# Early load of round 1's first expert weight into the idle `k.h` buffer, with round 1 unrolled on the sync and tensor engines

A Trainium2 kernel in raw Bass, reviewed for correctness before it was run.

## The reference

~~~python
import jax, jax.numpy as jnp
from jax import lax
import numpy as np
D_MODEL = 1024
BATCH = 1
SEQ = 256
DEPTH = 2
DEC_BATCH = 8
DEC_SEQ = 1
PAST_LEN = 2048
PAGE_SIZE = 128
N_MIXERS = 2
N_RET_LAYERS = (DEPTH + 1) // 2
N_GLA_LAYERS = DEPTH // 2
RET_HEADS = 4
RET_DK = D_MODEL // RET_HEADS
RET_DV = 2 * RET_DK
RET_CHUNK = 64
ROPE_BASE = 10000.0
GLA_HEADS = 4
GLA_DK = D_MODEL // (2 * GLA_HEADS)
GLA_DV = D_MODEL // GLA_HEADS
GLA_RANK = 16
GLA_TAU = 16.0
GLA_CHUNK = 16
N_EXPERTS = 64
TOP_K = 8
N_GROUPS = 8
TOPK_GROUPS = 4
D_EXPERT = D_MODEL // 4
D_SHARED = D_EXPERT
ROUTED_SCALE = 2.5
MOE_BLOCK = 128
EPS = 1e-6
kernel_name = "hybrid_retnet_gla_moe_adaln_step"
def rmsnorm(x, g):
    xf = x.astype(jnp.float32)
    y = xf * lax.rsqrt(jnp.mean(xf * xf, axis=-1, keepdims=True) + EPS)
    return (y * g.astype(jnp.float32)).astype(x.dtype)
def modulate(x, g, shift, scale):
    return rmsnorm(x, g) * (1 + scale[:, None, :]) + shift[:, None, :]
def rotary(x, pos):
    half = x.shape[-1] // 2
    inv = ROPE_BASE ** (-jnp.arange(half, dtype=jnp.float32) / half)
    ang = pos.astype(jnp.float32)[:, None] * inv[None, :]
    cos = jnp.cos(ang)[None, :, None, :]
    sin = jnp.sin(ang)[None, :, None, :]
    xf = x.astype(jnp.float32)
    x1, x2 = xf[..., :half], xf[..., half:]
    return jnp.concatenate([x1 * cos - x2 * sin, x1 * sin + x2 * cos], axis=-1)
def pad_time(x, tp):
    return jnp.pad(x, [(0, 0), (0, tp - x.shape[1])] + [(0, 0)] * (x.ndim - 2))
def to_chunks(x, L):
    B, Tp, H, d = x.shape
    return x.reshape(B, Tp // L, L, H, d).transpose(1, 0, 3, 2, 4)
def from_chunks(o, T):
    nC, B, H, L, d = o.shape
    return o.transpose(1, 0, 3, 2, 4).reshape(B, nC * L, H, d)[:, :T]
def retention_chunked(q, k, v, log_gamma, S0):
    T = q.shape[1]
    L = min(RET_CHUNK, T)
    tp = -(-T // L) * L
    valid = jnp.arange(tp) < T
    log_a = jnp.where(valid[:, None], log_gamma[None, :], 0.0)
    cum = jnp.cumsum(log_a.reshape(tp // L, L, -1).transpose(0, 2, 1), axis=-1)
    qc, kc, vc = (to_chunks(pad_time(a, tp), L) for a in (q, k, v))
    causal = jnp.tril(jnp.ones((L, L), dtype=bool))
    def step(S, inp):
        qb, kb, vb, cb = inp
        dec = jnp.exp(jnp.where(causal, cb[:, :, None] - cb[:, None, :], -jnp.inf))
        att = jnp.einsum('bhid,bhjd->bhij', qb, kb) * dec[None]
        o = (jnp.einsum('bhij,bhjv->bhiv', att, vb)
             + jnp.einsum('bhid,bhdv->bhiv', qb * jnp.exp(cb)[..., None], S))
        tot = cb[:, -1]
        kd = kb * jnp.exp(tot[:, None] - cb)[..., None]
        S = jnp.exp(tot)[:, None, None] * S + jnp.einsum('bhjd,bhjv->bhdv', kd, vb)
        return S, o
    S, oc = lax.scan(step, S0.astype(jnp.float32), (qc, kc, vc, cum))
    return from_chunks(oc, T), S
def gla_chunked(q, k, v, log_a, S0):
    T = q.shape[1]
    L = min(GLA_CHUNK, T)
    tp = -(-T // L) * L
    qc, kc, vc, ac = (to_chunks(pad_time(a, tp), L) for a in (q, k, v, log_a))
    cum = jnp.cumsum(ac, axis=3)
    causal = jnp.tril(jnp.ones((L, L), dtype=bool))
    def step(S, inp):
        qb, kb, vb, cb = inp
        qe = qb * jnp.exp(cb)
        ke = kb * jnp.exp(-cb)
        att = jnp.where(causal, jnp.einsum('bhid,bhjd->bhij', qe, ke), 0.0)
        o = jnp.einsum('bhij,bhjv->bhiv', att, vb) + jnp.einsum('bhid,bhdv->bhiv', qe, S)
        tot = cb[:, :, -1:, :]
        kd = kb * jnp.exp(tot - cb)
        S = jnp.exp(tot)[:, :, 0, :, None] * S + jnp.einsum('bhjd,bhjv->bhdv', kd, vb)
        return S, o
    S, oc = lax.scan(step, S0.astype(jnp.float32), (qc, kc, vc, cum))
    return from_chunks(oc, T), S
def retention_mixer(h, pos, S0, w_in, norm_g, w_out):
    B, T, _ = h.shape
    nqk, nv = RET_HEADS * RET_DK, RET_HEADS * RET_DV
    proj = h @ w_in
    q, k, v, g = jnp.split(proj, [nqk, 2 * nqk, 2 * nqk + nv], axis=-1)
    q = rotary(q.reshape(B, T, RET_HEADS, RET_DK), pos)
    k = rotary(k.reshape(B, T, RET_HEADS, RET_DK), pos) * (RET_DK ** -0.5)
    v = v.reshape(B, T, RET_HEADS, RET_DV).astype(jnp.float32)
    log_gamma = jnp.log1p(-jnp.power(2.0, -5.0 - jnp.arange(RET_HEADS, dtype=jnp.float32)))
    o, S = retention_chunked(q, k, v, log_gamma, S0)
    mu = jnp.mean(o, axis=-1, keepdims=True)
    var = jnp.mean(jnp.square(o - mu), axis=-1, keepdims=True)
    o = (o - mu) * lax.rsqrt(var + EPS) * norm_g.reshape(RET_HEADS, RET_DV).astype(jnp.float32)
    o = o.reshape(B, T, nv).astype(h.dtype) * jax.nn.silu(g)
    return o @ w_out, S.astype(S0.dtype)
def gla_mixer(h, S0, w_in, w_a1, w_a2, b_a, norm_g, w_out):
    B, T, _ = h.shape
    nqk, nv = GLA_HEADS * GLA_DK, GLA_HEADS * GLA_DV
    proj = h @ w_in
    q, k, v, r = jnp.split(proj, [nqk, 2 * nqk, 2 * nqk + nv], axis=-1)
    q = q.reshape(B, T, GLA_HEADS, GLA_DK).astype(jnp.float32) * (GLA_DK ** -0.5)
    k = k.reshape(B, T, GLA_HEADS, GLA_DK).astype(jnp.float32)
    v = v.reshape(B, T, GLA_HEADS, GLA_DV).astype(jnp.float32)
    z = ((h @ w_a1) @ w_a2 + b_a).astype(jnp.float32)
    log_a = (jax.nn.log_sigmoid(z) / GLA_TAU).reshape(B, T, GLA_HEADS, GLA_DK)
    o, S = gla_chunked(q, k, v, log_a, S0)
    o = o * lax.rsqrt(jnp.mean(o * o, axis=-1, keepdims=True) + EPS)
    o = o * norm_g.reshape(GLA_HEADS, GLA_DV).astype(jnp.float32)
    o = o.reshape(B, T, nv).astype(h.dtype) * jax.nn.silu(r)
    return o @ w_out, S.astype(S0.dtype)
def swiglu(x, wg, wu, wd):
    return (jax.nn.silu(x @ wg) * (x @ wu)) @ wd
def moe_ffn(h, w_router, router_bias, w_gate, w_up, w_down, ws_gate, ws_up, ws_down):
    Bsz, T, D = h.shape
    x = h.reshape(-1, D)
    N = x.shape[0]
    scores = jax.nn.sigmoid((x @ w_router).astype(jnp.float32))
    biased = scores + router_bias.astype(jnp.float32)
    grp_score = lax.top_k(biased.reshape(N, N_GROUPS, -1), 2)[0].sum(-1)
    _, top_g = lax.top_k(grp_score, TOPK_GROUPS)
    gmask = jnp.any(top_g[..., None] == jnp.arange(N_GROUPS)[None, None, :], axis=1)
    emask = jnp.repeat(gmask, N_EXPERTS // N_GROUPS, axis=1)
    _, idx = lax.top_k(jnp.where(emask, biased, -jnp.inf), TOP_K)
    wsel = jnp.take_along_axis(scores, idx, axis=1)
    wsel = wsel / jnp.sum(wsel, axis=-1, keepdims=True) * ROUTED_SCALE
    NK = N * TOP_K
    e_flat = idx.reshape(-1)
    tok_flat = jnp.repeat(jnp.arange(N), TOP_K)
    w_flat = wsel.reshape(-1)
    order = jnp.argsort(e_flat)
    e_s, tok_s, w_s = e_flat[order], tok_flat[order], w_flat[order]
    counts = jnp.bincount(e_flat, length=N_EXPERTS)
    padded = (counts + MOE_BLOCK - 1) // MOE_BLOCK * MOE_BLOCK
    start = jnp.cumsum(counts) - counts
    pend = jnp.cumsum(padded)
    pstart = pend - padded
    dest = pstart[e_s] + jnp.arange(NK) - start[e_s]
    cap = -(-(NK + N_EXPERTS * (MOE_BLOCK - 1)) // MOE_BLOCK) * MOE_BLOCK
    nb = cap // MOE_BLOCK
    xbuf = jnp.zeros((cap, D), x.dtype).at[dest].set(x[tok_s])
    block_expert = jnp.minimum(
        jnp.searchsorted(pend, jnp.arange(nb) * MOE_BLOCK, side='right'), N_EXPERTS - 1)
    def expert_block(args):
        xb, e = args
        return swiglu(xb, w_gate[e], w_up[e], w_down[e])
    ybuf = lax.map(expert_block, (xbuf.reshape(nb, MOE_BLOCK, D), block_expert)).reshape(cap, D)
    routed = jnp.zeros_like(x).at[tok_s].add(ybuf[dest] * w_s[:, None].astype(x.dtype))
    shared = swiglu(x, ws_gate, ws_up, ws_down)
    return (routed + shared).reshape(Bsz, T, D)
def trunk(x, c, pos0, s_ret, s_gla,
          ret_w_in, ret_norm_g, ret_w_out,
          gla_w_in, gla_w_a1, gla_w_a2, gla_b_a, gla_norm_g, gla_w_out,
          ada_w, ada_b, norm_mix_g, norm_ffn_g,
          moe_w_router, moe_router_bias, moe_w_gate, moe_w_up, moe_w_down,
          sh_w_gate, sh_w_up, sh_w_down, final_norm_g):
    T = x.shape[1]
    pos = pos0 + jnp.arange(T, dtype=jnp.int32)
    new_ret, new_gla = [], []
    for i in range(DEPTH):
        mod = jax.nn.silu(c) @ ada_w[i] + ada_b[i]
        sh1, sc1, g1, sh2, sc2, g2 = jnp.split(mod, 6, axis=-1)
        h = modulate(x, norm_mix_g[i], sh1, sc1)
        j = i // N_MIXERS
        if i % N_MIXERS == 0:
            m, S = retention_mixer(h, pos, s_ret[j], ret_w_in[j], ret_norm_g[j], ret_w_out[j])
            new_ret.append(S)
        else:
            m, S = gla_mixer(h, s_gla[j], gla_w_in[j], gla_w_a1[j], gla_w_a2[j],
                             gla_b_a[j], gla_norm_g[j], gla_w_out[j])
            new_gla.append(S)
        x = x + g1[:, None, :] * m
        h = modulate(x, norm_ffn_g[i], sh2, sc2)
        f = moe_ffn(h, moe_w_router[i], moe_router_bias[i], moe_w_gate[i], moe_w_up[i],
                    moe_w_down[i], sh_w_gate[i], sh_w_up[i], sh_w_down[i])
        x = x + g2[:, None, :] * f
    return rmsnorm(x, final_norm_g), jnp.stack(new_ret), jnp.stack(new_gla)
def setup_inputs(seed: int = 0) -> dict:
    key = jax.random.key(seed)
    ks = iter(jax.random.split(key, 40))
    def nrm(shape, scale):
        return jax.random.normal(next(ks), shape, jnp.float32) * scale
    def gain(shape):
        return 1.0 + nrm(shape, 0.02)
    D = D_MODEL
    ret_w = 2 * RET_HEADS * RET_DK + 2 * RET_HEADS * RET_DV
    gla_w = 2 * GLA_HEADS * GLA_DK + 2 * GLA_HEADS * GLA_DV
    return {
        "x_prompt": nrm((BATCH, SEQ, D), 1.0),
        "x_sample": nrm((DEC_BATCH, DEC_SEQ, D), 1.0),
        "state_ret": nrm((N_RET_LAYERS, DEC_BATCH, RET_HEADS, RET_DK, RET_DV), 0.1),
        "state_gla": nrm((N_GLA_LAYERS, DEC_BATCH, GLA_HEADS, GLA_DK, GLA_DV), 0.1),
        "c_prompt": nrm((BATCH, D), 1.0),
        "c_sample": nrm((DEC_BATCH, D), 1.0),
        "ret_w_in": nrm((N_RET_LAYERS, D, ret_w), D ** -0.5),
        "ret_norm_g": gain((N_RET_LAYERS, RET_HEADS * RET_DV)),
        "ret_w_out": nrm((N_RET_LAYERS, RET_HEADS * RET_DV, D), (RET_HEADS * RET_DV) ** -0.5),
        "gla_w_in": nrm((N_GLA_LAYERS, D, gla_w), D ** -0.5),
        "gla_w_a1": nrm((N_GLA_LAYERS, D, GLA_RANK), D ** -0.5),
        "gla_w_a2": nrm((N_GLA_LAYERS, GLA_RANK, GLA_HEADS * GLA_DK), GLA_RANK ** -0.5),
        "gla_b_a": nrm((N_GLA_LAYERS, GLA_HEADS * GLA_DK), 0.1),
        "gla_norm_g": gain((N_GLA_LAYERS, GLA_HEADS * GLA_DV)),
        "gla_w_out": nrm((N_GLA_LAYERS, GLA_HEADS * GLA_DV, D), (GLA_HEADS * GLA_DV) ** -0.5),
        "ada_w": nrm((DEPTH, D, 6 * D), 0.5 * D ** -0.5),
        "ada_b": nrm((DEPTH, 6 * D), 0.02),
        "norm_mix_g": gain((DEPTH, D)),
        "norm_ffn_g": gain((DEPTH, D)),
        "moe_w_router": nrm((DEPTH, D, N_EXPERTS), D ** -0.5),
        "moe_router_bias": nrm((DEPTH, N_EXPERTS), 0.01),
        "moe_w_gate": nrm((DEPTH, N_EXPERTS, D, D_EXPERT), D ** -0.5),
        "moe_w_up": nrm((DEPTH, N_EXPERTS, D, D_EXPERT), D ** -0.5),
        "moe_w_down": nrm((DEPTH, N_EXPERTS, D_EXPERT, D), D_EXPERT ** -0.5),
        "sh_w_gate": nrm((DEPTH, D, D_SHARED), D ** -0.5),
        "sh_w_up": nrm((DEPTH, D, D_SHARED), D ** -0.5),
        "sh_w_down": nrm((DEPTH, D_SHARED, D), D_SHARED ** -0.5),
        "final_norm_g": gain((D,)),
    }
def reference(x_prompt, x_sample, state_ret, state_gla, c_prompt, c_sample,
              ret_w_in, ret_norm_g, ret_w_out,
              gla_w_in, gla_w_a1, gla_w_a2, gla_b_a, gla_norm_g, gla_w_out,
              ada_w, ada_b, norm_mix_g, norm_ffn_g,
              moe_w_router, moe_router_bias, moe_w_gate, moe_w_up, moe_w_down,
              sh_w_gate, sh_w_up, sh_w_down, final_norm_g):
    weights = (ret_w_in, ret_norm_g, ret_w_out,
               gla_w_in, gla_w_a1, gla_w_a2, gla_b_a, gla_norm_g, gla_w_out,
               ada_w, ada_b, norm_mix_g, norm_ffn_g,
               moe_w_router, moe_router_bias, moe_w_gate, moe_w_up, moe_w_down,
               sh_w_gate, sh_w_up, sh_w_down, final_norm_g)
    b = x_prompt.shape[0]
    s_ret0 = jnp.zeros((N_RET_LAYERS, b, RET_HEADS, RET_DK, RET_DV), state_ret.dtype)
    s_gla0 = jnp.zeros((N_GLA_LAYERS, b, GLA_HEADS, GLA_DK, GLA_DV), state_gla.dtype)
    y_prompt, ret_prompt, gla_prompt = trunk(x_prompt, c_prompt, 0, s_ret0, s_gla0, *weights)
    y_sample, ret_sample, gla_sample = trunk(x_sample, c_sample, PAST_LEN, state_ret, state_gla,
                                             *weights)
    return (y_prompt, y_sample, ret_prompt, gla_prompt, ret_sample, gla_sample)
_drawn_inputs = setup_inputs
def setup_inputs(seed=0):
    import zlib
    import numpy as np
    out = dict(_drawn_inputs(seed))
    spreads = {}
    factors = {'ret_norm_g': 2.702, 'gla_norm_g': 5.946, 'final_norm_g': 3.088}
    for name, (base, spread) in spreads.items():
        noise = np.random.default_rng([zlib.crc32(name.encode()), seed]).standard_normal(out[name].shape)
        drawn = base * np.exp(spread * noise) if base else spread * noise
        out[name] = __import__('jax').numpy.asarray(drawn.astype(out[name].dtype))
    for name, factor in factors.items():
        out[name] = (out[name] * factor).astype(out[name].dtype)
    return out
~~~

## The kernel before

This version passed the check below.

Parts that the change does not touch are left out, as marked.

~~~python
import concourse.bass as bass
import numpy as np
from concourse import mybir
from contextlib import ExitStack
F32 = mybir.dt.float32
BF16 = mybir.dt.bfloat16
I32 = mybir.dt.int32
ALU = mybir.AluOpType
ACT = mybir.ActivationFunctionType
AX = mybir.AxisListType
P = 128
D = 1024
DC = D // P
TP = 256
NS = 8
T = TP + NS
NCOND = 1 + NS
DEPTH = 2
PAST = 2048
EPS = 1e-6
RH, RDK, RDV = 4, 256, 512
GH, GDK, GDV = 4, 128, 256
RANK = 16
TAU = 16.0
NE, TOPK, NG, TOPG = 64, 8, 8, 4
DE = D // 4
FC = DE // P
SCALE = 2.5
CAP = 64
XB = (T * TOPK - 1) // CAP
XPAIRS = (XB + 1) // 2
assert XB % 2 == 0
TT = 3
TOKENS = [(0, P), (P, P), (TP, NS)]
COPY, COPIES = 32, 96
EW = P + 6
EW4 = P + 12
IDX = 500
ABSENT = 2 * NS + TP
ROUTER = (DC + 1) * NE
RING = 12
SLOT = 2048
EPI = 4
ROUNDS = NE // EPI
HEAVY = 12
HEAVY_TILE = [(0, 0, 64), (1, 64, 32), (2, 96, 32)]
HEAVY_BLOCKS = [(0, 0), (0, 32), (1, 64), (2, 96)]
LIGHT_BLOCKS = [(e, 32 * e) for e in range(EPI)]
TAB = {}
# ... lines 50 to 55 left out
TABW = _at
def tables():
# ... lines 58 to 81 left out
    put("gtri", np.tile((g[None, :] < g[:, None]).reshape(1, -1), (P, 1)))
    put("iota", np.tile(np.arange(NE + 1)[None], (P, 1)))
# ... lines 84 to 86 left out
GAMMA = [float(1.0 - 2.0 ** (-5.0 - h)) for h in range(RH)]
# ... lines 88 to 96 left out
def build(nc, inp, out):
    ctx = ExitStack()
    with ctx:
        k = Core()
        k.nc, k.inp, k.out = nc, inp, out
        def sb(name, cols, dt=F32, parts=P):
            return ctx.enter_context(nc.sbuf_tensor(name, [parts, cols], dt))
        k.persistent = [nc.alloc_semaphore(name=n) for n in
                        [f"ring_full{s}" for s in range(RING)] + [f"ring_free{s}" for s in range(RING)]
                        + ["vector_step"]]
        k.stored = {n: nc.alloc_semaphore(name=n) for n in
                    ["state_stored"] + [f"sample_state_stored{b}" for b in range(8)]}
        k.gathered = [[nc.alloc_semaphore(name=f"moe{layer}_{n}") for n in ("rows_gathered", "extra_rows_gathered")]
                      for layer in range(DEPTH)]
        k.router = [nc.alloc_semaphore(name=f"moe{layer}_router_loaded") for layer in range(DEPTH)]
        k.mine = []
        k.pending = None
        k.sem = lambda name: k.mine.append(nc.alloc_semaphore(name=name)) or k.mine[-1]
# ... lines 115 to 129 left out
        k.h_rows = [nc.dram_tensor(f"h_rows{layer}", (ABSENT, D), F32, kind="Internal").ap() for layer in range(DEPTH)]
        k.condT = sb("condT", DC * 32)[:, :].rearrange("p (c s) -> p c s", c=DC)
        k.ps = ctx.enter_context(nc.psum_tensor("ps", [P, 8, 512], F32))
# ... lines 133 to 159 left out
def release_semaphores(k, old):
    for s in old:
        k.nc.release_semaphore(s)
# ... lines 163 to 210 left out
FIRST = 2
FILL = [7, 11]
SUM_BANK = 2
ROUND = [(n, 2 * p + e) for p in range(EPI // 2) for n in ("moe_w_gate", "moe_w_up") for e in range(2)]\
    + [("moe_w_down", e) for e in range(EPI)]
PLACE = {ne: i for i, ne in enumerate(ROUND)}
LIGHT_ROUND = [(n, e) for n in ("moe_w_gate", "moe_w_up", "moe_w_down") for e in range(EPI)]
LIGHT_PLACE = {ne: i for i, ne in enumerate(LIGHT_ROUND)}
ROWS = "(p k) n -> {} k n"
def slot(k, n, inner):
    s = n % RING
    return k.ring[:, s * SLOT:(s + 1) * SLOT].rearrange("p (k n) -> p k n", n=inner)
def load_until(k, sp, last):
    while k.issued < min(last, len(k.plan)):
        n = k.issued
        src = k.plan[n][1]
        if n >= RING:
            sp.wait_ge(k.ring_free[n % RING], n // RING)
        sp.dma_start(slot(k, n, src.shape[2]), src).then_inc(k.ring_full[n % RING], 16)
        k.issued += 1
def load_router(k, sp, layer):
# ... lines 232 to 238 left out
def wait_slot(k, pe, n):
    pe.wait_ge(k.ring_full[n % RING], 16 * (n // RING + 1))
def wait_used(k, eng, n):
    eng.wait_ge(k.ring_free[n % RING], n // RING + 1)
# ... lines 243 to 432 left out
IN_ORDER = [4, 5, 6, 7] + list(range(8, 16)) + [0, 1, 2, 3]
CONDITION_AFTER = {1: 2, 3: 3, 5: 4, 7: 5}
SAMPLES_HEAD_AT = {9: 0, 10: 1, 11: 2, 12: 3}
UNITS_FROM = {12: 0, 13: 2, 14: 4, 15: 6, 16: 8, 17: 11, 18: 14, 19: 17, 20: 20, 21: 23, 22: 26, 23: 29, 24: 32}
STATES_AT = {t: range((UNITS_FROM[t] + 1) // 2, (UNITS_FROM[t + 1] + 1) // 2) for t in range(12, 24)}
READS_MID = {16: [0]}
READS_AT = {16: [1], 18: [2], 19: [3], 20: [4], 22: [5], 23: [6]}
LATE = 6
OUT_HALF = 4
LATE_BANK = 2
def retention(k):
# ... lines 444 to 500 left out
    UNITS = 2 * len(states)
# ... lines 502 to 509 left out
    with nc.Block() as block:
# ... lines 511 to 988 left out
        def _(pool):
# ... lines 990 to 993 left out
            for i in range(len(states)):
# ... lines 995 to 998 left out
                pool.dma_start(out["ret_sample"][0, b, 2 * pair:2 * pair + 2].rearrange("h (c p) n -> p (h c) n", p=P),
                               slot(k, states[i], 512)).then_inc(s_ldb[i % 8], 16)
                if i >= 3:
                    free(i - 3)
# ... lines 1003 to 1014 left out
GLA_ORDER = [2, 3, 4, 5, 6, 7, 0, 1, 8, 9, 10, 11]
GLA_FIRST, GLA_MID, GLA_LATE = 8, 9, 10
GLA_MID_BANK = 5
GLA_STATES_AT = {6: 0, 7: 1, 8: 2, 9: 3}
GLA_SAMPLES_AT = [[0, 1], [2, 3, 4], [5, 6, 7], []]
GLA_READS_MID = [[], [1], [4], [7]]
GLA_READS_END = [[0], [2, 3], [5, 6], []]
GLA_OUT_BANK = [0, 1, 2, 4, 5, 6, 3, 7]
def gla(k, behind):
# ... lines 1024 to 1092 left out
    RET_STORED, RET_SAMPLES_STORED = 16 * 2 * RH, 16 * 2
# ... lines 1094 to 1098 left out
    with nc.Block() as block:
# ... lines 1100 to 1110 left out
        def _(pool):
# ... lines 1112 to 1121 left out
            def store_samples(i):
                pool.wait_ge(s_new, 2 * GH * (i + 1))
                pool.dma_start(out["gla_sample"][0, 2 * i:2 * i + 2].rearrange("b h p n -> p (b h) n"),
                               slot(k, states[i], GDV)).then_inc(s_stb[i], 16)
            store_prompt(0)
            store_samples(0)
# ... lines 1128 to 1667 left out
def final(k, behind):
# ... lines 1669 to 1675 left out
    n_gain = k.stage["final_gain"]
    gain = slot(k, n_gain, D)[:, 0, :]
    with nc.Block() as block:
        @block.scalar
        def _(act):
# ... lines 1681 to 1719 left out
                for half in range(2):
                    cols = slice(half * 512, (half + 1) * 512)
                    sp.wait_ge(s_half, 2 * t + half + 1)
                    sp.dma_start(out["y_prompt"][0, t * P:(t + 1) * P, cols], y[:, t, cols]).then_inc(s_st, 16)
            sp.wait_ge(s_st, 16 * 5)
def experts(k, layer):
    nc, inp = k.nc, k.inp
    sc = k.scratch
    at = [0]
    def area(cols):
        at[0] += cols
        assert at[0] <= k.size, at[0]
        return sc[:, at[0] - cols:at[0]]
    tag = f"moe{layer}"
    old = retire_semaphores(k)
    PAIRS = EPI // 2
    LAST = ROUNDS - 1
    RANKED = NE - EPI
    def tiles(r):
        return {HEAVY: PAIRS + 1, LAST - 1: 1, LAST: 1}.get(r, PAIRS) if isinstance(r, int) else PAIRS
    def light(r):
        return tiles(r) == 1
    def done_tiles(r, late):
        return sum(tiles(q) for q in range(r)) if isinstance(r, int) else PAIRS * r + late
    def own_done(r):
        return sum(min(tiles(q), PAIRS) for q in range(r + 1)) if isinstance(r, int) else PAIRS * r + PAIRS
    spare = k.h.rearrange("p c t -> p (c t)")
    xg = area(PAIRS * DC * P).rearrange("p (b c n) -> p b c n", b=PAIRS, c=DC)
    xtok = area(PAIRS * D).rearrange("p (b d) -> p b d", b=PAIRS)
    hot = area(TT * EPI * CAP // 2).bitcast(BF16).rearrange("p (t e s) -> p t e s", t=TT, e=EPI)
    eye_w = area(PAIRS * TT * EW // 2).bitcast(BF16).rearrange("p (b t n) -> p b t n", b=PAIRS, t=TT)
    slot_area = area((PAIRS + 1) * T // 2)
    slot_token = slot_area.bitcast(BF16).rearrange("p (b t) -> p b t", b=PAIRS + 1)
    last_token = slot_area[:, 0:T]
    xg_of = lambda p: xg[:, p] if p < PAIRS else spare[:, 0:D].rearrange("p (c n) -> p c n", c=DC)
    xtok_of = lambda p: xtok[:, p] if p < PAIRS else spare[:, D:2 * D]
    sh_silu = sc[:, at[0]:at[0] + FC * T].rearrange("p (m t) -> p m t", m=FC)
    sh_hid = sc[:, at[0] + FC * T:at[0] + 2 * FC * T].rearrange("p (m t) -> p m t", m=FC)
    silu = area((PAIRS + 1) * DE).rearrange("p (b f) -> p b f", b=PAIRS + 1)
    hid = area((PAIRS + 1) * DE).rearrange("p (b f) -> p b f", b=PAIRS + 1)
    hid_t = area((PAIRS + 1) * DE).rearrange("p (b m s) -> p b m s", b=PAIRS + 1, m=FC)
    hot4 = area(TT * P // 2).bitcast(BF16).rearrange("p (t s) -> p t s", t=TT)
    eye_w4 = area(TT * EW4 // 2 + 1).bitcast(BF16)[:, 0:TT * EW4].rearrange("p (t n) -> p t n", t=TT)
    own4 = area(TT * 12).rearrange("p (t n) -> p t n", t=TT)
    third_parts = k.tab[:, 0:3 * D // 2].bitcast(BF16).rearrange("p (s d) -> p s d", s=3)
    assert TAB["decay"][1] >= 3 * D // 2
    row_area = area(PAIRS * 3 * D // 2)
    row_parts = row_area.bitcast(BF16).rearrange("p (b s d) -> p b s d", b=PAIRS, s=3)
    parts_of = lambda p: row_parts[:, p] if p < PAIRS else third_parts
    token_rows = row_area.rearrange("p (t d) -> p t d", t=TT)
    last_rows = row_area[:, 0:D]
    rest = area(2 * 512).rearrange("p (b n) -> p b n", b=2)
    acc = area(DC * T).rearrange("p (c t) -> p c t", c=DC)
    w_parts = area(TT * NE * 3 // 2).bitcast(BF16).rearrange("p (t e s) -> p t e s", t=TT, e=NE)
    own = area(PAIRS * TT * 6).rearrange("p (b t n) -> p b t n", b=PAIRS, t=TT)
# ... lines 1775 to 1815 left out
    fill = k.places["ada"][4 * FILL[layer]:4 * FILL[layer] + 4]
    n_sh, n_moe = k.stage[f"shared{layer}"], k.stage[f"moe{layer}"]
    n_end = n_moe + ROUNDS * RING
    ident16 = k.ident16[:, :]
# ... lines 1820 to 1834 left out
    (s_hot, s_idx, s_idxc, s_gat, g_even, g_odd, s_ht, s_htc, s_own, s_sil, s_hid, s_hidt, s_hidtc, s_dn,
     s_rhi, s_rest, s_mid, s_part, s_scat, s_add, s_count) = (k.sem(f"{tag}_{n}") for n in (
         "one_hot", "rows_listed", "rows_listed_out", "gathered", "gathered_out_even",
         "gathered_out_odd", "slots_first", "slots_first_out", "slot_weight", "silu", "hidden",
# ... lines 1839 to 1848 left out
    H_GATE_UP, H_SLOTS, H_DOWN = 1, 2, 3
    x_gu_load, x_dn_load = k.sem(f"{tag}_extra_gate_up_loaded"), k.sem(f"{tag}_extra_down_loaded")
    X_LOADS = [(0, 0), (1, 0), (0, 1), (1, 1), (2, 0), (2, 1)]
    KEPT = len(X_LOADS)
# ... lines 1853 to 1855 left out
    def read_pairs(eng, name):
        eng.wait_ge(s_count, 2)
        extra_pairs[name] = eng.value_load(number, min_val=0, max_val=XPAIRS)
    def hidden_chunk(p, m):
        return hid[:, p, :].rearrange("p (q m) -> p m q", m=FC)[:, m, :]
    def place(kind, e, of=PLACE):
        return n_moe + of[(kind, e)]
    XSTEPS = 11
# ... lines 1864 to 1881 left out
    def place_tokens(v, i):
# ... lines 1883 to 1902 left out
            link(nc.vector.tensor_tensor(w_picked, w_parts,
                                         some[:, j].unsqueeze(3).to_broadcast([P, TT, NE, 3]), ALU.mult))
            link(nc.vector.tensor_reduce(w_sum[:, j], w_picked.rearrange("p t e s -> p t s e"), AX.X, ALU.add))
        link(nc.vector.tensor_scalar(limits, limits, 2.0 * CAP, None, ALU.add))
        link(nc.vector.tensor_copy(eye_w[:, 0, :, P:EW].rearrange("p t (b s) -> p b t s", b=2), w_sum[:, 0:2]))
        assert steps[0] == XSTEPS
        v.sem_inc(x_hot, 1)
    def expert_weight(name, e):
        w = inp[name][layer].rearrange("e " + ROWS.format("e p"), p=P)
        return w[bass.ds(e, 1)].rearrange("o p k n -> (o p) k n")
    def load_extra(sp, loads, experts_):
        for kind, j in loads:
            src = expert_weight(("moe_w_gate", "moe_w_up", "moe_w_down")[kind], experts_[j])
            sp.dma_start(slot(k, x_slots[kind, j], src.shape[2]), src)\
                .then_inc(x_dn_load if kind == 2 else x_gu_load, 16)
    def block_expert(sp, at):
        return sp.value_load(extra[0:1, at:at + 1] if isinstance(at, int) else extra[0:1, bass.ds(at, 1)],
                             min_val=0, max_val=NE - 1)
    def pair_experts(sp, i):
        return [block_expert(sp, 2 * i + 1 + j) for j in range(2)]
    def expert_at(eng, i):
        return eng.value_load(order[0:1, bass.ds(i, 1)], min_val=0, max_val=NE - 1)
    DOWN_BANK = (2, 3, 6, 7)
    THIRD_BANK = 7
    with nc.Block() as block:
        @block.sync
        def _(sp):
            load_until(k, sp, n_sh + 3 + RING)
            sp.wait_ge(s_count, 1)
            def load_round(r, loads, of):
                expert_of = [expert_at(sp, r * EPI + e) for e in range(EPI)]
                for name, e in loads:
                    n = place(name, e, of)
                    src = expert_weight(name, expert_of[e])
                    sp.wait_ge(k.ring_free[n % RING], r + n // RING)
                    sp.dma_start(slot(k, n, src.shape[2]), src).then_inc(k.ring_full[n % RING], 16)
            with sp.Fori(1, HEAVY) as r:
                load_round(r, ROUND, PLACE)
            load_round(HEAVY, LIGHT_ROUND, LIGHT_PLACE)
            with sp.Fori(HEAVY + 1, LAST - 1) as r:
                load_round(r, ROUND, PLACE)
            load_round(LAST - 1, LIGHT_ROUND, LIGHT_PLACE)
            load_round(LAST, LIGHT_ROUND[:2 * EPI], LIGHT_PLACE)
            expert_of = [expert_at(sp, LAST * EPI + e) for e in range(EPI)]
            for half in range(2):
                cols = slice(half * 512, (half + 1) * 512)
                for e in range(EPI):
                    n = place("moe_w_down", e, LIGHT_PLACE)
                    if half == 0:
                        sp.wait_ge(k.ring_free[n % RING], LAST + n // RING)
                    sp.dma_start(slot(k, n, D)[:, :, cols], expert_weight("moe_w_down", expert_of[e])[:, :, cols])\
                        .then_inc(s_first_half if half == 0 else k.ring_full[n % RING], 16)
            read_pairs(sp, "sp")
        @block.gpsimd
        def _(pool):
            nc.gpsimd.memset(xtok, 0.0).then_inc(s_eye, 1)
            for p in range(PAIRS):
                for t in range(2):
                    nc.gpsimd.tensor_copy(eye_w[:, p, t, 0:P], ident16).then_inc(s_eye, 1)
                nc.gpsimd.tensor_copy(eye_w[:, p, 2, P - NS:P], ident16[:, 0:NS]).then_inc(s_eye, 1)
            for t in range(2):
                nc.gpsimd.tensor_copy(eye_w4[:, t, 0:P], ident16).then_inc(s_eye, 1)
            nc.gpsimd.tensor_copy(eye_w4[:, 2, P - NS:P], ident16[:, 0:NS]).then_inc(s_eye, 1)
            clear_semaphores(pool, old)
# ... lines 1967 to 2010 left out
        def four_slots_first(pe):
# ... lines 2012 to 2015 left out
            return mm
        def four_up(p, name, bank, blocks, of=PLACE):
            j = int(name == "moe_w_up")
            for c in range(DC):
                for e, lo in blocks:
                    n = place(name, e, of)
                    mm = nc.tensor.matmul(k.ps[lo:lo + 32, bank, j * DE:(j + 1) * DE], xg_of(p)[:, c, lo:lo + 32],
                                          slot(k, n, DE)[:, c, :], start=(c == 0), stop=(c == DC - 1))
                    if c == DC - 1 and (e, lo + 32) not in blocks:
                        mm.then_inc(k.ring_free[n % RING], 1)
        def four_down(p, blocks, half, of=PLACE):
            for m in range(FC):
                for e, lo in blocks:
                    n = place("moe_w_down", e, of)
                    mm = nc.tensor.matmul(k.ps[lo:lo + 32, 6 + half, :], hid_t[:, p, m, lo:lo + 32],
                                          slot(k, n, D)[:, m, half * 512:(half + 1) * 512],
                                          start=(m == 0), stop=(m == FC - 1))
                    if m == FC - 1 and half == 1 and (e, lo + 32) not in blocks:
                        mm.then_inc(k.ring_free[n % RING], 1)
            if half == 0:
                mm.then_inc(s_dn, 1)
        def wait_light(pe, r, name):
            for e in range(EPI):
                n = place(name, e, LIGHT_PLACE)
                pe.wait_ge(k.ring_full[n % RING], 16 * (r + n // RING + 1))
        def slots_first(pe):
            for p in range(PAIRS):
                mm = spread_slots(pe, p)
            mm.then_inc(s_ht, 1)
        def last_spread(pe, follow):
            d = done_tiles(LAST, 0)
            pe.wait_ge(s_htc, LAST + 1)
            for half in range(2):
# ... lines 2049 to 2055 left out
                for c in range(4 * half, 4 * half + 4):
                    pe.wait_ge(s_add, DC * (LAST + 1) + c - 1)
                    nc.tensor.matmul(k.ps[:, c % 2, 0:T], last_rows[:, c * P:(c + 1) * P], last_token,
                                     start=True, stop=True).then_inc(s_scat, 1)
                    if half and follow:
                        follow(pe, c - 2)
        def spread(pe, r, late=0, n=PAIRS):
            d = done_tiles(r, late)
            pe.wait_ge(s_htc, r + 1)
            for c in range(DC):
# ... lines 2066 to 2068 left out
                for p in range(n):
                    for s in range(3):
                        mm = nc.tensor.matmul(k.ps[:, c % 2, 0:T], parts_of(p)[:, s, c * P:(c + 1) * P],
                                              slot_token[:, p, :], start=(p == 0 and s == 0),
                                              stop=(p == n - 1 and s == 2))
                mm.then_inc(s_scat, 1)
        def x_rows(pe, c):
            pe.wait_ge(s_add, DC * (LAST + 1) + c + 1)
            mm = final_rows(k, pe, c)
            if c % 4 == 3:
                mm.then_inc(s_final, 1)
        def hidden_first(pe, p, bank, d, at=0):
            pe.wait_ge(s_hid, d + p + 1)
            for m in range(FC):
                mm = nc.tensor.transpose(k.ps[:, bank, at + m * P:at + (m + 1) * P], hidden_chunk(p, m), ident)
            mm.then_inc(s_hidt, 1)
        def pe_round(pe, r, late=0):
            first, last = isinstance(r, int) and r == 0, isinstance(r, int) and r == LAST
            heavy = tiles(r) > PAIRS
            d = done_tiles(r, late)
            pe.wait_ge(g_even, d + tiles(r))
            pe.wait_ge(g_odd, d + tiles(r))
            if light(r):
                wait_light(pe, r, "moe_w_gate")
                four_up(0, "moe_w_gate", 2, LIGHT_BLOCKS, LIGHT_PLACE)
            for p in range(0 if light(r) or heavy else PAIRS):
                for j, name in enumerate(("moe_w_gate", "moe_w_up")):
                    for e in (2 * p, 2 * p + 1):
                        n = place(name, e)
                        pe.wait_ge(k.ring_full[n % RING], 16 * (r + n // RING + 1))
                    for c in range(DC):
                        for e in (2 * p, 2 * p + 1):
                            n, lo = place(name, e), CAP * (e % 2)
                            mm = nc.tensor.matmul(k.ps[lo:lo + CAP, 2 + p, j * DE:(j + 1) * DE],
                                                  xg[:, p, c, lo:lo + CAP], slot(k, n, DE)[:, c, :],
                                                  start=(c == 0), stop=(c == DC - 1))
                            if c == DC - 1:
                                mm.then_inc(k.ring_free[n % RING], 1)
            for j, name in enumerate(("moe_w_gate", "moe_w_up") if heavy else ()):
                for p in range(PAIRS):
                    for e in (2 * p, 2 * p + 1):
                        n = place(name, e, LIGHT_PLACE)
                        pe.wait_ge(k.ring_full[n % RING], 16 * (r + n // RING + 1))
                    for c in range(DC):
                        for e in (2 * p, 2 * p + 1):
                            n, lo = place(name, e, LIGHT_PLACE), CAP * (e % 2)
                            mm = nc.tensor.matmul(k.ps[lo:lo + CAP, 2 + p, j * DE:(j + 1) * DE],
                                                  xg[:, p, c, lo:lo + CAP], slot(k, n, DE)[:, c, :],
                                                  start=(c == 0), stop=(c == DC - 1))
                            if c == DC - 1 and e >= len(HEAVY_TILE):
                                mm.then_inc(k.ring_free[n % RING], 1)
                            elif c == DC - 1 and j == 1 and e == 1:
                                mm.then_inc(h_done, 1)
                pe.wait_ge(s_rest, 2 * d)
                four_up(PAIRS, name, THIRD_BANK, HEAVY_BLOCKS, LIGHT_PLACE)
            if not first:
                spread(pe, r - 1, late, tiles(r - 1))
                pe.wait_ge(s_part, 2 * d)
            if light(r):
                wait_light(pe, r, "moe_w_up")
                four_up(0, "moe_w_up", 3, LIGHT_BLOCKS, LIGHT_PLACE)
            for p in range(min(tiles(r), PAIRS)):
                if heavy:
                    hidden_first(pe, p, 6, d, at=p * DE)
                else:
                    hidden_first(pe, p, 6 + p, d)
            if not last:
# ... lines 2136 to 2139 left out
                if heavy:
                    four_slots_first(pe).then_inc(h_done, 1)
                elif isinstance(r, int) and light(r + 1):
                    four_slots_first(pe).then_inc(s_ht, 1)
                else:
                    slots_first(pe)
            if light(r):
                pe.wait_ge(s_hidtc, d + 1)
                if last:
                    pe.wait_ge(s_first_half, 16 * EPI)
                else:
                    wait_light(pe, r, "moe_w_down")
                for half in range(1 if last else 2):
                    four_down(0, LIGHT_BLOCKS, half, LIGHT_PLACE)
            for p in range(0 if light(r) else PAIRS):
                pe.wait_ge(s_hidtc, d + 2)
                for e in (2 * p, 2 * p + 1):
                    n = place("moe_w_down", e)
                    pe.wait_ge(k.ring_full[n % RING], 16 * (r + n // RING + 1))
                for half in range(2):
                    if p:
                        pe.wait_ge(s_rest, 2 * d + 2 * (p - 1) + half + 1)
                    elif heavy and half:
                        pe.wait_ge(s_hid, d + PAIRS + 1)
                    for m in range(FC):
                        for e in (2 * p, 2 * p + 1):
                            n, lo = place("moe_w_down", e), CAP * (e % 2)
                            mm = nc.tensor.matmul(k.ps[lo:lo + CAP, 6 + half, :], hid_t[:, p, m, lo:lo + CAP],
                                                  slot(k, n, D)[:, m, half * 512:(half + 1) * 512],
                                                  start=(m == 0), stop=(m == FC - 1))
                            if m == FC - 1 and half == 0:
                                if e % 2:
                                    mm.then_inc(s_dn, 1)
                            elif m == FC - 1 and not (heavy and e < len(HEAVY_TILE)):
                                mm.then_inc(k.ring_free[n % RING], 1)
                            elif m == FC - 1 and e == 1:
                                mm.then_inc(h_done, 1)
                if heavy and p == 0:
                    hidden_first(pe, PAIRS, 3, d)
                    pe.wait_ge(s_rhi, 2 * d + 1)
                    slots_first(pe)
            if heavy:
                pe.wait_ge(s_hidtc, d + 3)
                for half in range(2):
                    pe.wait_ge(s_rest, 2 * d + 2 * (PAIRS - 1) + half + 1)
                    four_down(PAIRS, HEAVY_BLOCKS, half)
            if not isinstance(r, int) or r + 2 <= LAST:
                list_rows(pe, r + 2)
        @block.tensor
        def _(pe):
# ... lines 2190 to 2196 left out
            def shared(j, m, chunks):
                w = slot(k, n_sh + j, DE)
                for c in chunks:
                    mm = nc.tensor.matmul(k.ps[:, 2 + 2 * j + m, 0:T], w[:, c, m * P:(m + 1) * P], k.h[:, c, :],
# ... lines 2201 to 2217 left out
            token_major(1, *TOKENS[1])
            wait_slot(k, pe, n_sh)
            pe.wait_ge(s_fmod, 1)
            shared(0, 0, range(DC)).then_inc(s_shg, 1)
            token_major(2, *TOKENS[2])
            shared(0, 1, range(DC)).then_inc(k.ring_free[n_sh % RING], 1)
            pe.wait_ge(s_ch, 1)
            for u in range(TT + 1):
# ... lines 2226 to 2229 left out
            mm.then_inc(s_rk, 1)
            wait_slot(k, pe, n_sh + 1)
            shared(1, 0, range(DC))
            pe.wait_ge(s_natc, TT)
            list_rows(pe, 0, bank=6)
            shared(1, 1, range(DC)).then_inc(k.ring_free[(n_sh + 1) % RING], 1)
            pe.wait_ge(s_eye, 1 + 3 * (PAIRS + 1))
            pe.wait_ge(s_w0, 1)
            pe.wait_ge(s_shh, FC)
            slots_first(pe)
            wait_slot(k, pe, n_sh + 2)
            w = slot(k, n_sh + 2, D)
            pe.wait_ge(s_idxc, 1)
            for c in range(DC):
                if c >= 4:
                    pe.wait_ge(s_shx, c - 3)
                for m in range(FC):
                    mm = nc.tensor.matmul(k.ps[:, DOWN_BANK[c % 4], 0:T], w[:, m, c * P:(c + 1) * P], sh_hid[:, m],
                                          start=(m == 0), stop=(m == FC - 1))
                mm.then_inc(s_shd if c < DC - 1 else k.ring_free[(n_sh + 2) % RING], 1)
                if c == 1:
                    pe.wait_ge(s_ranked, 1)
                    nc.tensor.matmul(k.ps[0:1, 0, 0:RANKED], k.row16[0:NE, 0:1], by_rank, start=True, stop=True)\
                        .then_inc(s_sorted, 1)
            pe.wait_ge(s_count, 1)
            gather(pe, 0)
            pe.wait_ge(s_shx, DC)
            list_rows(pe, 1, bank=6)
            pe_round(pe, 0)
            with pe.Fori(1, HEAVY - 2) as r:
                pe_round(pe, r)
            for r in range(HEAVY - 2, LAST):
                pe_round(pe, r)
            read_pairs(pe, "pe")
        def one_hot(v):
            nc.vector.tensor_tensor(hot, left[:, :, 0:EPI].unsqueeze(3).to_broadcast([P, TT, EPI, CAP]),
                                    slot_number.unsqueeze(1).unsqueeze(1).to_broadcast([P, TT, EPI, CAP]),
                                    ALU.is_equal).then_inc(s_hot, 1)
        def slots_of(to, of, e, wide):
            return nc.vector.tensor_tensor(to, of[:, :, bass.ds(e, 1)].to_broadcast([P, TT, wide]),
                                           slot_number[:, 0:wide].unsqueeze(1).to_broadcast([P, TT, wide]),
                                           ALU.is_equal)
        def weights_of(to, e):
            return nc.vector.tensor_copy(to, w_parts[:, :, bass.ds(e, 1), :].rearrange("p t o s -> p t (o s)"))
        def take(eng, r, b, copy, sem, late=0):
            for p in range(tiles(r)):
                eng.wait_ge(s_gat, 2 * done_tiles(r, late) + 2 * p + b + 1)
                copy(xg_of(p)[:, 4 * b:4 * b + 4, :].rearrange("p c n -> p (c n)"), k.ps[:, b, :]).then_inc(sem, 1)
        def last_of(kind, r, p):
            if light(r):
                return place(kind, EPI - 1, LIGHT_PLACE)
            return place(kind, 2 * p + 1 if p < PAIRS else HEAVY_BLOCKS[-1][0],
                         LIGHT_PLACE if tiles(r) > PAIRS else PLACE)
        def rows_done(eng, r, p, half, d):
            if half == 0:
                eng.wait_ge(s_dn, d + p + 1)
            elif tiles(r) > PAIRS and p == 0:
                eng.wait_ge(h_done, H_DOWN)
            else:
                n = last_of("moe_w_down", r, p)
                eng.wait_ge(k.ring_free[n % RING], r + n // RING + 1)
        def rank_experts(v):
            link = lambda ins: k.dve.link(v, ins)
            link(nc.vector.scalar_tensor_tensor(load_key, count, float(NE), iota[:, 0:NE], ALU.mult, ALU.add))
            link(nc.vector.memset(load_key[:, 0:EPI], -1.0))
            link(nc.vector.scalar_tensor_tensor(compare[0:NE, 0:NE], load_key[0:NE], 1.0, ident[0:NE, 0:NE],
                                                ALU.mult, ALU.mult, accum_out=own_key[0:NE]))
# ... lines 2297 to 2300 left out
        def list_order(v):
            v.wait_ge(s_sorted, 1)
            listed = k.ps[0:1, 0, 0:RANKED]
            h0, n_heavy = HEAVY * EPI, len(HEAVY_TILE)
            for to, of, n in ((EPI, n_heavy, h0 - EPI), (h0, 0, n_heavy), (h0 + n_heavy, h0 - EPI + n_heavy, NE - h0 - n_heavy)):
                ins = nc.vector.tensor_scalar(order[0:1, to:to + n], listed[:, of:of + n], -1.0, float(TP),
                                              ALU.mult, ALU.add)
            ins.then_inc(s_count, 1)
            v.wait_ge(s_count, 1)
        def count_blocks(v):
            link = lambda ins: k.dve.link(v, ins)
            nc.vector.max(out=heaviest, in_=load_key)
            link(nc.vector.tensor_scalar(light_key, load_key, -1.0, None, ALU.mult))
            link(nc.vector.memset(light_key[:, 0:EPI], -1.0e6))
            link(nc.vector.max(out=lightest, in_=light_key))
            link(nc.vector.tensor_scalar(load_bonus, load_key, heaviest[:, 2:3], None, ALU.is_ge))
            link(nc.vector.scalar_tensor_tensor(load_bonus, load_key, heaviest[:, 0:1], load_bonus, ALU.is_ge, ALU.add))
            link(nc.vector.scalar_tensor_tensor(load_bonus, light_key, lightest[:, 2 * EPI - 1:2 * EPI], load_bonus,
                                                ALU.is_ge, ALU.subtract))
            link(nc.vector.tensor_scalar(load_bonus, load_bonus, -32.0, None, ALU.mult))
# ... lines 2321 to 2331 left out
        def find_experts(v):
# ... lines 2333 to 2345 left out
            nc.vector.memset(limits[:, 1:3], 1.0 + CAP)
            nc.vector.memset(limits[:, 3:4], 1.0 + 2 * CAP).then_inc(s_count, 1)
        def add_spread(v, r):
            v.wait_ge(s_add, DC * (r + 1))
# ... lines 2350 to 2359 left out
        def next_slots(v, r, of):
            v.wait_ge(s_ht, r)
            if light(r):
                for e, lo in LIGHT_BLOCKS:
                    weights_of(eye_w4[:, :, P + 3 * e:P + 3 * e + 3], of[e])
                    ins = slots_of(hot4[:, :, lo:lo + 32], left, of[e], 32)
                ins.then_inc(s_hot, 1)
                return
            for e in range(EPI):
                weights_of(eye_w[:, e // 2, :, P + 3 * (e % 2):P + 3 * (e % 2) + 3], of[e])
            if tiles(r) > PAIRS:
                for e, lo, wide in HEAVY_TILE:
                    slots_of(hot4[:, :, lo:lo + wide], over, of[e], wide)
                for i, (e, lo) in enumerate(HEAVY_BLOCKS):
# ... lines 2374 to 2460 left out
        def scalar_round(act, r, late=0):
# ... lines 2462 to 2464 left out
            for p in range(tiles(r)):
# ... lines 2466 to 2470 left out
                bank = 2 + p if p < PAIRS else THIRD_BANK
                nc.scalar.activation(silu[:, p, :], k.ps[:, bank, 0:DE], ACT.Silu).then_inc(s_sil, 1)
            if first:
                act.wait_ge(s_ht, 1)
# ... lines 2475 to 2502 left out
        def _(v):
# ... lines 2504 to 2569 left out
            nc.vector.tensor_copy(eye_w[:, :, :, P:EW], w_parts[:, :, 0:EPI, :].rearrange(
                "p t (b e) s -> p b t (e s)", b=PAIRS)).then_inc(s_w0, 1)
            wait_used(k, v, n_sh + 1)
            for m in range(FC):
                v.wait_ge(s_shs, m + 1)
# ... lines 2575 to 2591 left out
        def _(act):
# ... lines 2593 to 2610 left out
            for m in range(FC):
                if m == 0:
                    act.wait_ge(s_shg, 1)
                else:
                    wait_used(k, act, n_sh)
                nc.scalar.activation(sh_silu[:, m], k.ps[:, 2 + m, 0:T], ACT.Silu).then_inc(s_shs, 1)
                if m == 0:
                    token_rows_out(2, NS)
            for c in range(DC):
                if c < DC - 1:
                    act.wait_ge(s_shd, c + 1)
                else:
                    wait_used(k, act, n_sh + 2)
                nc.scalar.copy(acc[:, c, :], k.ps[:, DOWN_BANK[c % 4], 0:T]).then_inc(s_shx, 1)
            take(act, 0, 1, nc.scalar.copy, g_odd)
# ... lines 2626 to 2744 left out
    def tail_vector(v):
# ... lines 2746 to 2752 left out
        with v.If(pairs > 0):
# ... lines 2754 to 2757 left out
            with v.Fori(0, pairs) as i:
# ... lines 2759 to 2765 left out
                nc.vector.scalar_tensor_tensor(hid[:, 0, :], silu[:, 0, :], slot_weight[:, 0:1],
                                               k.ps[:, 2, DE:2 * DE], ALU.mult, ALU.mult).then_inc(x_hid, 1)
                for half in range(2):
                    cols = slice(half * 512, (half + 1) * 512)
# ... lines 2770 to 2794 left out
    def tail_scalar(act):
        pairs = extra_pairs["act"]
        with act.If(pairs > 0):
            scalar_round(act, LAST)
            with act.Fori(0, pairs) as i:
# ... lines 2800 to 2809 left out
                act.wait_ge(x_gu, i + 1)
                nc.scalar.activation(silu[:, 0, :], k.ps[:, 2, 0:DE], ACT.Silu).then_inc(x_sil, 1)
                act.wait_ge(x_hidt, i + 1)
                nc.scalar.copy(hid_t[:, 0].rearrange("p m s -> p (m s)"), k.ps[:, 3, 0:DE]).then_inc(x_hidtc, 1)
                for half in range(2):
                    act.wait_ge(x_dn, 2 * i + half + 1)
# ... lines 2816 to 2841 left out
_INS = ["x_prompt", "x_sample", "state_ret", "state_gla", "c_prompt", "c_sample", "ret_w_in", "ret_norm_g",
# ... lines 2843 to 2845 left out
_OUTS = [("y_prompt", (1, TP, D)), ("y_sample", (NS, 1, D)), ("ret_prompt", (1, 1, RH, RDK, RDV)),
         ("gla_prompt", (1, 1, GH, GDK, GDV)), ("ret_sample", (1, NS, RH, RDK, RDV)),
         ("gla_sample", (1, NS, GH, GDK, GDV))]
def kernel(**inputs):
# ... lines 2850 to 2853 left out
    for name in _INS + ["tables"]:
        a = np.ascontiguousarray(tables() if name == "tables" else inputs[name])
        arrays[f"in_{name}"] = a
        inp[name] = nc.dram_tensor(f"in_{name}", a.shape, mybir.dt.from_np(a.dtype), kind="ExternalInput").ap()
    for name, shape in _OUTS:
        out[name] = nc.dram_tensor(f"out_{name}", shape, F32, kind="ExternalOutput").ap()
# ... lines 2860 to 2863 left out
~~~

## The change

While the sync queue waits for the shared expert's down weight to free its ring slot, the code starts the first gate weight of round 1. It puts that weight in `k.h`, which has no reader left once the shared up projection is done. Round 1 is peeled out of the loops so that the tensor engine takes this one weight from `ahead`. The load and its use still advance `ring_full` and `ring_free` of the skipped slot, so later rounds keep their count formulas.

~~~diff
--- before.py
+++ after.py
@@ -1743,8 +1743,10 @@
         return sum(tiles(q) for q in range(r)) if isinstance(r, int) else PAIRS * r + late
     def own_done(r):
         return sum(min(tiles(q), PAIRS) for q in range(r + 1)) if isinstance(r, int) else PAIRS * r + PAIRS
     spare = k.h.rearrange("p c t -> p (c t)")
+    AHEAD = ROUND[0]
+    ahead = spare[:, 0:SLOT].rearrange("p (k n) -> p k n", n=DE)
     xg = area(PAIRS * DC * P).rearrange("p (b c n) -> p b c n", b=PAIRS, c=DC)
     xtok = area(PAIRS * D).rearrange("p (b d) -> p b d", b=PAIRS)
     hot = area(TT * EPI * CAP // 2).bitcast(BF16).rearrange("p (t e s) -> p t e s", t=TT, e=EPI)
     eye_w = area(PAIRS * TT * EW // 2).bitcast(BF16).rearrange("p (b t n) -> p b t n", b=PAIRS, t=TT)
@@ -1926,18 +1928,23 @@
     THIRD_BANK = 7
     with nc.Block() as block:
         @block.sync
         def _(sp):
+            load_until(k, sp, n_sh + 3 + RING - 1)
+            sp.wait_ge(s_count, 1)
+            wait_used(k, sp, n_sh + 1)
+            sp.dma_start(ahead, expert_weight(AHEAD[0], expert_at(sp, EPI + AHEAD[1])))\
+                .then_inc(k.ring_full[place(*AHEAD) % RING], 16)
             load_until(k, sp, n_sh + 3 + RING)
-            sp.wait_ge(s_count, 1)
             def load_round(r, loads, of):
                 expert_of = [expert_at(sp, r * EPI + e) for e in range(EPI)]
                 for name, e in loads:
                     n = place(name, e, of)
                     src = expert_weight(name, expert_of[e])
                     sp.wait_ge(k.ring_free[n % RING], r + n // RING)
                     sp.dma_start(slot(k, n, src.shape[2]), src).then_inc(k.ring_full[n % RING], 16)
-            with sp.Fori(1, HEAVY) as r:
+            load_round(1, ROUND[1:], PLACE)
+            with sp.Fori(2, HEAVY) as r:
                 load_round(r, ROUND, PLACE)
             load_round(HEAVY, LIGHT_ROUND, LIGHT_PLACE)
             with sp.Fori(HEAVY + 1, LAST - 1) as r:
                 load_round(r, ROUND, PLACE)
@@ -2098,10 +2105,11 @@
                         pe.wait_ge(k.ring_full[n % RING], 16 * (r + n // RING + 1))
                     for c in range(DC):
                         for e in (2 * p, 2 * p + 1):
                             n, lo = place(name, e), CAP * (e % 2)
+                            w = ahead if isinstance(r, int) and r == 1 and (name, e) == AHEAD else slot(k, n, DE)
                             mm = nc.tensor.matmul(k.ps[lo:lo + CAP, 2 + p, j * DE:(j + 1) * DE],
-                                                  xg[:, p, c, lo:lo + CAP], slot(k, n, DE)[:, c, :],
+                                                  xg[:, p, c, lo:lo + CAP], w[:, c, :],
                                                   start=(c == 0), stop=(c == DC - 1))
                             if c == DC - 1:
                                 mm.then_inc(k.ring_free[n % RING], 1)
             for j, name in enumerate(("moe_w_gate", "moe_w_up") if heavy else ()):
@@ -2255,9 +2263,10 @@
             gather(pe, 0)
             pe.wait_ge(s_shx, DC)
             list_rows(pe, 1, bank=6)
             pe_round(pe, 0)
-            with pe.Fori(1, HEAVY - 2) as r:
+            pe_round(pe, 1)
+            with pe.Fori(2, HEAVY - 2) as r:
                 pe_round(pe, r)
             for r in range(HEAVY - 2, LAST):
                 pe_round(pe, r)
             read_pairs(pe, "pe")
~~~

## The check

The check is the build for the chip, then a run in the instruction-level simulator with its race detector on. The run must end, and the outputs must be finite and agree with the reference within bounds. The ways it can end:

A. it passes
B. a data race: two accesses to the same memory (SBUF, PSUM or DRAM) that nothing orders, a PSUM bank conflict among them
C. a semaphore race: a wait that different increments can meet, or an increment or clear that is not ordered with a wait and can change what the wait sees
D. deadlock or hang: instructions wait on each other for ever, whether the build finds the cycle, the simulator stops, or the run times out
E. NaN or inf turns up in an output or on the way
F. wrong values: finite, but they differ from the reference by more than the check allows
G. a read of memory that was never written or still holds another tile's data, or an access out of bounds
H. the build refuses the kernel: no space, an operand or instruction that the hardware rules do not allow, or a check of the builder such as low-precision accumulation
I. the chip stops the program with an error

## The review, before the run

**Shapes.** `spare` has 8·264 = 2112 columns, so `spare[:, 0:SLOT]` fits. `expert_weight` for the gate gives [128, 8, 256], which matches `ahead`. `AHEAD` is `("moe_w_gate", 0)` with `PLACE` 0, so `ROUND[1:]` omits exactly that load.

**Writing over `k.h`.** The shared gate and up matmuls read `k.h`. The increment on `shared(1, 1)` is PE's last such matmul, and `wait_used(k, sp, n_sh + 1)` waits for it. PE runs in order, so its earlier reads are covered, and the writers are behind PE's own `s_fmod` wait. The next use of `spare` is the third tile of round `HEAVY`. Its gather and copies follow PE work of later rounds, so they come after round 1's read. Any rows not gathered hold finite weights in place of finite activations.

**`order` and progress.** `expert_at(sp, EPI + 0)` runs after `s_count` reaches 1, and `list_order` has written `order[4]` by then. `s_count` needs PE to reach `c == 1` of shared down, which needs only slot `n_sh + 2`, already loaded. The postponed load `n_moe + 11` reuses that slot. No cycle appears.

**`ring_free` of slot s0 = n_moe % 12.** Let q = n_moe // 12, with `n_moe = n_sh + 3` as the `load_until` bounds imply. Round 0 brings the count to q + 1. Round 1's matmul from `ahead` brings it to q + 2. The round 2 load waits for 2 + q. This is correct.

**`ring_full` totals of s0.** The load of `n_moe` brings 16(q + 1), the ahead load 16(q + 2) and round 2 16(q + 3). PE waits for these values in rounds 0, 1 and 2. The totals agree, but ordering is a separate question.

**`ring_full` ordering, the place that deserves the least trust.** Previously a second load on a slot was issued only after `sp.wait_ge(k.ring_free[n % RING], r + n // RING)`. PE had therefore already waited for and consumed the earlier load. At most one DMA per ring semaphore was in flight.

The ahead load drops that guard. It waits for `s_count` and for `ring_free` of the `n_sh + 1` slot, and neither says that the load of `n_moe` has landed. PE's first wait for that load is in `pe_round(pe, 0)`, after shared down, `gather(pe, 0)` and `list_rows(pe, 1, bank=6)`. The ahead DMA is issued during shared down.

So the load of `n_moe` and the ahead load can both be outstanding, each adding 16 to `ring_full[s0]`. Round 0's `pe.wait_ge(k.ring_full[n % RING], 16 * (r + n // RING + 1))` can then be met by some completions of each, or by the ahead load alone. PE could start on slot s0 before its bytes land.

Issuing both from SP does not help. The Trainium skill's DMA page says that completion is not FIFO per issuing engine, and warns that two in-flight DMAs sharing a semaphore let a wait pass early. The old code respects this: `s_first_half` is separate from `ring_full` for the split down weight, and `s_ldb[i % 8]` and `s_stb[i]` are separate semaphores. In simulated time the first load probably finishes long before, so values would likely be right, but a race detector needs an order.

A dedicated semaphore for the ahead load, with round 1's first wait on it, would remove the ambiguity. The s0 counts of later rounds would then need adjusting.

**Unrolled round 1.** `pe_round(pe, 1)` takes the ordinary path: `done_tiles(1, 0)` = 2, `light(2)` is false, `list_rows` gets 3, and the loop resumes at 2. PSUM banks and instruction order per round are unchanged. Five more `value_load` calls per layer on SP are a small build risk.

Chances: A 15%, B 8%, C 70%, D 2%, E 0.5%, F 1%, G 1%, H 2%, I 0.5%.

Forecast: C.

## The result

The version failed with a semaphore race.

~~~text
SemaphoreRace: PE (I-3577) waits for semaphore $111 ring_full11 >= 112, which can be met by SP (I-223) (incremented it to 112) and also by SP (I-2583) (incremented it to 128): on hardware the wait may pass after either.
~~~

## The repair

A later version passed the same check. Against the failing version:

~~~diff
--- before.py
+++ after.py
@@ -1926,18 +1926,19 @@
         return eng.value_load(order[0:1, bass.ds(i, 1)], min_val=0, max_val=NE - 1)
     DOWN_BANK = (2, 3, 6, 7)
     THIRD_BANK = 7
     with nc.Block() as block:
         @block.sync
         def _(sp):
             load_until(k, sp, n_sh + 3 + RING - 1)
             sp.wait_ge(s_count, 1)
             wait_used(k, sp, n_sh + 1)
+            wait_slot(k, sp, place(*AHEAD))
             sp.dma_start(ahead, expert_weight(AHEAD[0], expert_at(sp, EPI + AHEAD[1])))\
                 .then_inc(k.ring_full[place(*AHEAD) % RING], 16)
             load_until(k, sp, n_sh + 3 + RING)
             def load_round(r, loads, of):
                 expert_of = [expert_at(sp, r * EPI + e) for e in range(EPI)]
                 for name, e in loads:
                     n = place(name, e, of)
                     src = expert_weight(name, expert_of[e])
                     sp.wait_ge(k.ring_free[n % RING], r + n // RING)
~~~

## Why

The fault is the new DMA into `ahead`. It adds 16 to `ring_full` of the slot that round 0's first gate weight already uses, and nothing makes that earlier load land first.

**The numbers.** Round 0 waits with `pe.wait_ge(k.ring_full[n % RING], 16 * (r + n // RING + 1))`. For semaphore `ring_full11` and value 112 with r = 0, this gives n // 12 = 6 and n % 12 = 11, so n = 83. `AHEAD` is `ROUND[0]`, which has place 0, so `place(*AHEAD)` is `n_moe`. The message therefore fits `n_moe` = 83, and the waiter fits PE's wait for expert 0's gate weight in `pe_round(pe, 0)`.

- The ordinary load of 83 takes the semaphore from 96 to 112. This fits I-223.
- The `ahead` load takes it from 112 to 128. This fits I-2583.

**The missing order.** Before the `ahead` DMA, SP passes these points:

- `load_until(k, sp, n_sh + 3 + RING - 1)` ensures that load 83 has been issued, not that it has landed.
- `sp.wait_ge(s_count, 1)` says that `order` is written.
- `wait_used(k, sp, n_sh + 1)` says that PE is done with the shared up weight, and with it `k.h`.

None of these concerns `ring_full11`. PE's own wait for 112 comes later in PE's code than the shared down projection, and SP does not wait for PE to reach it. Both loads can thus be outstanding while PE waits for 112. In the simulated run the counts went 112, then 128. By the semaphore's rules alone the second load could supply the increments PE waits for while the first is still writing slot 11.

The ordinary ring loads of the expert rounds avoid this. Each later load on a slot first waits on `ring_free`, which PE there increments on the last matmul that reads the slot. PE has then already passed its wait on the previous load. The `ahead` load writes a different buffer, so it needs no free slot. Without that wait it lost the ordering of the semaphore as well.

**The repair.** The one added line is `wait_slot(k, sp, place(*AHEAD))`. SP now waits until `ring_full11` is at least 16 · (83 // 12 + 1) = 112 before it issues the `ahead` DMA. Until then only load 83 can bring the count from 96 to 112. When PE later sees 112 or more, slot 11 holds its weight, even if the second load has already counted.

That cures the race. It restores a real order and removes no check. It cannot block in a cycle either, since load 83 has been issued before it.

Later counts need no change. PE's round 1 waits for 128, and round 2's load still waits for `ring_free11` to reach 2 + 6 = 8, which PE's round 1 matmul supplies.

The repair touches nothing else. The postponed `load_until`, the peeled round 1 and the choice of `ahead` as operand are the same in the version that passed.

**Not settled.** The value 83 is derived from the message; the lines that build the plan are left out. It is smaller than the ROUNDS · RING = 192 loads of one expert stage, which suggests layer 0. Whether layer 1 would have raised the same report is not shown, because only one report is printed.

## On a chip

It can do harm on a chip: the Trainium skill's DMA page says that two DMAs in flight on one semaphore can let a wait pass before the earlier one has landed, and reports stale partitions observed on trn2. PE would then multiply with old bytes of slot 11 and give wrong values without an error. The run does not show how likely that is here, and load 83 may usually be finished long before.

## The review in hindsight

The review was right. The deciding step was comparing the new load with the old guard `sp.wait_ge(k.ring_free[n % RING], r + n // RING)`, and seeing that this wait had also kept one DMA in flight per ring semaphore. It separated "The totals agree" from the ordering question, and its 16(q + 1) and 16(q + 2) become 112 and 128 for q = 6.

One statement is too firm: "The ahead DMA is issued during shared down." The waits on `s_count` and `ring_free` only set an earliest moment, and nothing holds SP to that interval. The race does not depend on it, because no issue time is ordered after PE's wait.

The proposed dedicated semaphore would have meant adjusting later counts. The repair that passed needs only SP to wait for the first load on the existing semaphore. No run of the dedicated semaphore is shown.

## What to carry to other kernels

When a load is moved ahead of its turn or into a spare buffer, list what the skipped wait guaranteed. A wait for a free slot may also be what keeps two DMAs from counting on one semaphore at once. Correct totals per trip are not enough: for each wait on a semaphore that DMAs raise, check that no DMA beyond the awaited count can be issued until that count has landed. If it can, wait on the first completion before issuing the second, as the repair here does.
